# A change to a kernel

A Trainium2 kernel in Tile. Each change is traced through the code before it is run; then its result is given, and at the end why.

## The inputs

From the reference program:

~~~python
D_MODEL = 2048
BATCH = 1
SEQ = 256
DEPTH = 2
HEAD_DIM = 128
HA = 8
GA = 2
RA = HA // GA
HB = 8
WIN = 128
BLK = 128
GRID_W = 64
NA_KH = 8
NA_KW = 16
ROT_DIM = HEAD_DIM // 4
ROPE_THETA = 500000.0
D_FF = 5632
CONV_W = 3
EPS = 1e-6
NEG_INF = -1e30
QA_W = HA * HEAD_DIM
KA_W = GA * HEAD_DIM
QB_W = HB * HEAD_DIM
IN_SIZES = (QA_W, KA_W, KA_W, QB_W, QB_W, QB_W, D_MODEL, D_MODEL)
IN_COLS = QA_W + 2 * KA_W + 3 * QB_W + 2 * D_MODEL
kernel_name = "hybrid_window_gqa_neighbourhood_convffn_adaln"
_drawn_inputs = setup_inputs
def setup_inputs(seed: int = 0) -> dict:
    key = jax.random.key(seed)
    ks = jax.random.split(key, 22)
    def nrm(k, shape, scale):
        return jax.random.normal(k, shape, jnp.float32) * scale
    L, D = DEPTH, D_MODEL
    return {
        "x": nrm(ks[0], (BATCH, SEQ, D), 1.0),
        "c": nrm(ks[1], (BATCH, D), 1.0),
        "ada_w": nrm(ks[2], (L, D, 6 * D), 0.5 * D ** -0.5),
        "ada_b": nrm(ks[3], (L, 6 * D), 0.02),
        "norm_mix": 1.0 + nrm(ks[4], (L, D), 0.05),
        "norm_ffn": 1.0 + nrm(ks[5], (L, D), 0.05),
        "w_in": nrm(ks[6], (L, D, IN_COLS), D ** -0.5),
        "qn_a": 1.0 + nrm(ks[7], (L, HEAD_DIM), 0.05),
        "kn_a": 1.0 + nrm(ks[8], (L, HEAD_DIM), 0.05),
        "qn_b": 1.0 + nrm(ks[9], (L, HEAD_DIM), 0.05),
        "kn_b": 1.0 + nrm(ks[10], (L, HEAD_DIM), 0.05),
        "sink_a": nrm(ks[11], (L, HA), 1.0),
        "rel_bias_b": nrm(ks[12], (L, HB, 2 * NA_KH - 1, 2 * NA_KW - 1), 0.5),
        "w_proj_a": nrm(ks[13], (L, QA_W, D), QA_W ** -0.5),
        "w_proj_b": nrm(ks[14], (L, QB_W, D), QB_W ** -0.5),
        "w_out": nrm(ks[15], (L, D, D), D ** -0.5),
        "w_up": nrm(ks[16], (L, D, 2 * D_FF), D ** -0.5),
        "conv_w": nrm(ks[17], (L, CONV_W, 2 * D_FF), CONV_W ** -0.5),
        "conv_b": nrm(ks[18], (L, 2 * D_FF), 0.02),
        "w_down": nrm(ks[19], (L, D_FF, D), D_FF ** -0.5),
    }
def setup_inputs(seed=0):
    import zlib
    import numpy as np
    out = dict(_drawn_inputs(seed))
    spreads = {}
    factors = {'norm_mix': 8.0,
     'qn_a': 8.0,
     'kn_a': 8.0,
     'qn_b': 8.0,
     'kn_b': 8.0,
     'sink_a': 8.0,
     'conv_b': 7.016}
    for name, (base, spread) in spreads.items():
        noise = np.random.default_rng([zlib.crc32(name.encode()), seed]).standard_normal(out[name].shape)
        drawn = base * np.exp(spread * noise) if base else spread * noise
        out[name] = __import__('jax').numpy.asarray(drawn.astype(out[name].dtype))
    for name, factor in factors.items():
        out[name] = (out[name] * factor).astype(out[name].dtype)
    return out
~~~

## The kernel

This version passes the check below. Parts that the changes do not touch are left out, as marked.

~~~python
from collections import deque
from contextlib import ExitStack, nullcontext
import concourse.bass as bass
import concourse.tile as tile
from concourse import mybir
from concourse._compat import with_exitstack
from concourse.masks import make_identity
F32 = mybir.dt.float32
F32R = mybir.dt.float32r
AF = mybir.ActivationFunctionType
ALU = mybir.AluOpType
AX = mybir.AxisListType
P = 128
L = 2
D = 2048
S = 256
KC = D // P
HEAD = 128
HA, GA, HB = 8, 2, 8
ROT = HEAD // 4
HALF = ROT // 2
FF = 5632
FC = FF // P
EPS = 1e-6
# ... lines 25 to 38 stand in the diff
        parts.append(([range(a, e) for a, e in zip(at, ends)], range(gat, gend)))
        at, gat = ends, gend
    return parts
FIRST_TURN = 3
OUT_TURNS = [range(0, FIRST_TURN)] + [[mo] for mo in range(FIRST_TURN, KC)]
ADA_PLAN_0 = [(38, 32), (58, 48), (76, 66), (84, 70), (98, 80), (108, 80), (231, 143)]
ADA_PLAN_1 = [(8, 143), (76, 166), (84, 168), (99, 176), (108, 176), (128, 184), (142, 192)]
FIRST_RATE = [1.1, 0.85, 0.7]
ENDING = 15
WARM_IN = [8, 12, 6]
OWN = {2: "o", 3: "o", 4: "b1"}
AHEAD = 2
LATE = 3
BARE = [8, 12]
# ... lines 53 to 58 stand in the diff
ADA_ORDER = [i for part in ADA_ORDER for i in part]
def block_stream(l):
    seq = []
    bare = BARE[0] if l else 0
    if l:
        for kc in range(KC):
            seq += [("w_in", kc, GATE_A // P + mo) for mo in range(SIDE)]
        for mo in range(SIDE, bare):
            seq += [("w_in", kc, GATE_A // P + mo) for kc in range(KC)]
    for parts, gates in k_parts(l):
        for g, part in zip(QKV_GROUPS, parts):
            for kc in part:
                seq += [("w_in", kc, g // P + j) for j in range(4)]
        for mo in range(bare, KC):
            seq += [("w_in", kc, GATE_A // P + mo) for kc in gates]
    for mo in range(KC):
        seq += [("w_proj_a", kc, mo) for kc in range(HA)]
    for mo in range(KC):
        seq += [("w_in", kc, GATE_B // P + mo) for kc in range(KC)]
    for mo in range(KC):
        seq += [("w_proj_b", kc, mo) for kc in range(HB)]
    for mos in OUT_TURNS:
        seq += [("w_out", kc, mo) for kc in range(KC) for mo in mos]
    for gi, chunks in enumerate(FF_GROUPS):
        cols = [c + h * FC for c in chunks for h in range(2)]
        if gi == 0:
            for kc in range(KC):
                seq += [("w_up", kc, m) for m in cols[:SIDE]]
            cols = cols[SIDE:]
        for m in cols:
            seq += [("w_up", kc, m) for kc in range(KC)]
        for mos in OUT_TURNS:
            seq += [("w_down", kc, mo) for kc in chunks for mo in mos]
    return seq
OFF, ROW = 48, 64
STREAMS = [block_stream(l) for l in range(L)]
UB = 16
NU = len(STREAMS[0]) // UB
NA = len(ADA_ORDER)
@with_exitstack
def encoder(ctx: ExitStack, tc: tile.TileContext, a: dict, out: bass.AP):
    nc = tc.nc
    pool = lambda name, bufs, **kw: ctx.enter_context(tc.tile_pool(name=name, bufs=bufs, **kw))
    skips = []
    def skip(n, p=None):
        skips.append((p or pool(f"skip{len(skips)}", 1)).tile([P, n // 4], F32, name=f"skip{len(skips)}"))
        nc.vector.memset(skips[-1][:], 0.0)
    const = pool("const", 1)
    lay = pool("lay", 2)
    rawp = pool("raw", 4)
# ... lines 109 to 115 stand in the diff
    ident = const.tile([P, P], F32, name="ident")
    make_identity(nc, ident[:])
    mean = const.tile([P, 1], F32, name="mean")
    nc.vector.memset(mean[:], 1.0 / D)
    mhalf = const.tile([P, 8], F32, name="mhalf")
    nc.vector.memset(mhalf[:], -0.5)
    eps = const.tile([P, 1], F32, name="eps")
    nc.vector.memset(eps[:], EPS)
    def load(src, shape, name, p=const, **kw):
        t = p.tile(shape, F32, name=name, **kw)
        nc.sync.dma_start(t[:], src)
        return t
    cact = const.tile([P, D], F32, name="cact")
    nc.sync.dma_start(cact[:1], a["c"])
    one = sm.tile([1, P], F32, name="one", tag="one", bufs=1)
    nc.vector.memset(one[:], 1.0)
    for i in range(0, D, 512):
        cb = ax.tile([P, 512], F32, name="cb", tag="ax")
        nc.tensor.matmul(cb[:], one[:], cact[:1, i : i + 512], start=True, stop=True)
        nc.scalar.activation(out=cact[:, i : i + 512], in_=cb[:], func=AF.Silu)
    x = const.tile([P, KC, S], F32, name="x")
    skip(64, const)
    skip(224)
    sp = pool("s", 1)
    def place(tag, n, dt, name):
        return sp.tile([P, n, S], dt, name=name, tag=tag)
    def chunks_of(p, tag, room, name, n=None):
        n = n or room
        t = p.tile([P, room * 2 * S], F32R, name=name, tag=tag)
        at = [2 * S * k + (ROW - OFF if k == n - 1 < room - 1 else 0) for k in range(n)]
        return [t[:, i : i + 2 * S].rearrange("p (a s) -> p a s", a=2) for i in at]
    def led(name):
        t = hp.tile([P, KC * 2 * S + OFF], F32R, name=name, tag="h")
        at = [0] + [OFF + 2 * S * k for k in range(1, KC)]
        return [t[:, i : i + 2 * S].rearrange("p (a s) -> p a s", a=2) for i in at]
    def paired(dt, name):
        t = ev.tile([P, 2 * S + ROW], dt, name=name, tag="u", bufs=2)
        return t[:, ROW - OFF : ROW - OFF + 2 * S].rearrange("p (a s) -> p a s", a=2)
    mods, amods, nrms, done = {}, {}, {}, {0: 0, 1: 0}
    own = {}
    def ada(l):
        mod = lay.tile([P, 96], F32, name=f"mod{l}", tag="mod")
        ab = load(a["ab"][l], [P, 96], f"ab{l}", lay, tag="ab")
        nrm = load(a["nrm"][l], [P, 2, KC], f"nrm{l}", lay, tag="nrm")
        amod = lay.tile([P, 2, KC], F32, name=f"amod{l}", tag="amod")
        mods[l], amods[l] = mod, amod
        for n, i in enumerate(ADA_ORDER):
            if l == 0 and n in OWN:
# ... lines 164 to 167 left out
                raw = t[:, KC // 2 * k : KC // 2 * (k + 1)].rearrange("p k s -> p (k s)")
            else:
                raw = rawp.tile([P, D], F32, name=f"aw{l}_{n}", tag="raw")
# ... lines 171 to 175 left out
            part, kc = divmod(i, KC)
# ... lines 177 to 184 left out
    class Paced:
# ... lines 186 to 189 left out
        def add(self, gen, rate, late=0.0):
# ... lines 191 to 214 left out
    def unit(l, u):
        raw = rawp.tile([P, UB * P], F32, name=f"w{l}_{u}", tag="raw")
# ... lines 217 to 219 left out
        at = OFF if streamed else 0
# ... lines 221 to 229 left out
    def feature_block(ps, hl, j, act, first, last):
        hi, lo = hl[:, 0, j * P : (j + 1) * P], hl[:, 1, j * P : (j + 1) * P]
        out = ps[:, : act[0].shape[-1]]
        nc.tensor.matmul(out, hi, act[0], start=first, stop=False)
        nc.tensor.matmul(ps[:, :S], hi, act[1], start=False, stop=False)
        nc.tensor.matmul(out, lo, act[0], start=False, stop=last)
    class Stream:
        def __init__(self, l):
            self.l, self.u, self.at = l, 0, UB
            self.halves = None
            self.ahead = deque()
        def prefetch(self, n):
            for _ in range(n):
# ... lines 243 to 246 left out
        def next_block(self):
            if self.at == UB:
# ... lines 249 to 252 left out
                self.u, self.at = self.u + 1, 0
            j = self.at
            self.at += 1
            return self.halves[j // 8], j % 8
        def features(self, acts, evacs, late=None, at={}):
            pss = [mm.tile([P, 512], F32, name=f"ps{self.l}_{self.u}_{self.at}_{m}", tag="mm") for m in range(len(evacs))]
            for i, act in enumerate(acts):
                if late and i == len(acts) - LATE:
                    late()
                if i in at:
                    at[i]()
                for ps in pss:
                    hl, j = self.next_block()
                    feature_block(ps, hl, j, (act[:, 0], act[:, 1]) if not isinstance(act, tuple) else act, i == 0, i == len(acts) - 1)
                    if self.at == UB:
# ... lines 268 to 270 left out
        def tokens(self, h, kcs):
            pss = [mm.tile([P, 512], F32, name=f"ps{self.l}_{self.u}_t{t}", tag="mm") for t in range(2)]
            for kc in kcs:
                for _ in range(4):
                    hl, j = self.next_block()
                j -= 3
                hi, lo = hl[:, 0, j * P : (j + 4) * P], hl[:, 1, j * P : (j + 4) * P]
                for t, ps in enumerate(pss):
                    xh, xl = (h[kc][:, i, t * P : (t + 1) * P] for i in range(2))
                    nc.tensor.matmul(ps[:], xh, hi, start=kc == kcs[0], stop=False)
                    nc.tensor.matmul(ps[:], xh, lo, start=False, stop=False)
                    nc.tensor.matmul(ps[:], xl, hi, start=False, stop=kc == kcs[-1])
# ... lines 283 to 291 stand in the diff
            for _ in range(n):
                tc.keep_in_program_order(nc.tensor.matmul(ps[:, :P], ident[:], ident[:], start=True, stop=True))
    class Squares:
        def __init__(self, name):
# ... lines 296 to 302 stand in the diff
            if mo == KC - 1:
                self.last = sq
        def total(self, i, src):
            for t in range(2):
                tc.keep_in_program_order(
                    nc.tensor.matmul(self.ps[:, i, t : t + 1], src[:, t * P : (t + 1) * P], mean[:], start=True, stop=True)
                )
        def first(self):
            self.total(0, self.acc)
            self.head = sm.tile([P, 2], F32, name="nsa", tag="nsa")
            nc.vector.tensor_scalar(out=self.head[:], in0=self.ps[:, 0], scalar1=EPS, scalar2=None, op0=ALU.add)
    def rsqrt(dst, src, n, k):
        nc.vector.tensor_scalar(out=src, in0=src, scalar1=1.0 / n, scalar2=EPS, op0=ALU.mult, op1=ALU.add)
        nc.gpsimd.tensor_tensor(out=dst, in0=src, in1=mhalf[:, :k], op=ALU.pow)
    def spread(rs, warmth=0):
        rb = ax.tile([P, 512], F32, name="rb", tag="ax")
        for t in range(2):
            tc.keep_in_program_order(
                nc.tensor.transpose(rb[:, t * P : (t + 1) * P], rs[:, t : t + 1].broadcast_to([P, P]), ident[:])
            )
        warm(warmth)
        rbs = ev.tile([P, S], F32, name="rbs", tag="sqa", bufs=1)
        nc.scalar.copy(rbs[:], rb[:, :S])
        return rbs
    def roots(ss):
# ... lines 328 to 349 stand in the diff
            if w:
                n, homes = 4, ["a", "b0", "b1", "y0", "y1", "y2"]
            else:
                n, homes = 5, ["a", "b0", "b1"]
            self.half = 320 if w else 288
            self.chunks = []
            for tag in homes + ["qn"]:
                size, k = {"a": (12, n), "b": (12, n), "y": (4, 1), "q": (4, 1)}[tag[0]]
                home, kw = (at, {"bufs": 1}) if tag == "qn" else (sp, {})
                t = home.tile([P, size * S], F32R, name=f"bare{l}_{w}_{tag}", tag=tag, **kw)
                for i in range(k):
                    off = 2 * self.half * i + (0 if self.chunks else ROW - OFF)
                    c = t[:, off : off + 2 * self.half].rearrange("p (a s) -> p a s", a=2)
                    self.chunks.append((c[:, 0, : S + 2], c[:, 1, :S]))
            assert len(self.chunks) == KC
        def add(self, kc):
            need(self.l, 48 * self.w + 2 * kc + 2)
# ... lines 367 to 376 stand in the diff
            self.sums.total(1, self.sums.last)
            ss = sm.tile([P, 2], F32, name="nss", tag="nss")
            nc.vector.tensor_tensor(out=ss[:], in0=self.sums.head[:], in1=self.sums.ps[:, 1], op=ALU.add)
            self.rs = roots(ss)
        def roots(self):
            self.rbs = spread(self.rs)
            self.h = led(f"h{self.l}_{self.w}")
            self.steps = normed(self.l, self.w, self.h, self.rbs)
# ... lines 385 to 395 stand in the diff
        n = heads * HEAD
        ss = sm.tile([P, 8], F32, name="qss", tag="qss")
        for t, ps in enumerate(pss):
            sq = at.tile([P, 512], F32, name="qsq", tag="qsq", bufs=1)
            nc.scalar.activation(out=sq[:, :n], in_=ps[:, cols : cols + n], func=AF.Square)
            nc.vector.tensor_reduce(
                out=ss[:, t * heads : (t + 1) * heads], in_=sq[:, :n].rearrange("p (h d) -> p h d", d=HEAD), axis=AX.X, op=ALU.add
            )
        rs = sm.tile([P, 8], F32, name="qrs", tag="qrs")
        rsqrt(rs[:, : 2 * heads], ss[:, : 2 * heads], HEAD, 2 * heads)
        def norm():
            qn = at.tile([P, 2, 4, HEAD], F32, name="qn", tag="qn", bufs=1)
            for t, ps in enumerate(pss):
                nc.vector.tensor_tensor(
                    out=qn[:, t, :heads],
                    in0=ps[:, cols : cols + n].rearrange("p (h d) -> p h d", d=HEAD),
                    in1=rs[:, t * heads : (t + 1) * heads].unsqueeze(2).broadcast_to([P, heads, HEAD]),
                    op=ALU.mult,
                )
            if rot is not None:
                x1, x2 = qn[:, :, :heads, :HALF], qn[:, :, :heads, HALF:ROT]
                tab = [rot[:, i].unsqueeze(2).broadcast_to([P, 2, heads, HALF]) for i in range(4)]
                tm = []
                for i in range(2):
                    z = ev.tile([P, S], F32, name=f"rt{i}", tag="z")
                    z = z[:].rearrange("p (i t h d) -> p i t h d", i=2, t=2, h=4)
                    tm += [z[:, 0, :, :heads], z[:, 1, :, :heads]]
                for i, src in enumerate((x1, x2, x2, x1)):
                    nc.vector.tensor_tensor(out=tm[i], in0=src, in1=tab[i], op=ALU.mult)
                nc.vector.tensor_tensor(out=x1, in0=tm[0], in1=tm[1], op=ALU.subtract)
                nc.vector.tensor_tensor(out=x2, in0=tm[2], in1=tm[3], op=ALU.add)
            bg.defer(lambda: turn(qn))
        def turn(qn):
            for t in range(2):
                ps = ax.tile([P, 4, P], F32, name="qtp", tag="ax")
                for h in range(heads):
                    nc.tensor.transpose(ps[:, h], qn[:, t, h], ident[:])
                nc.scalar.activation(
                    out=dst[:, :, t * P : (t + 1) * P], in_=ps[:, :heads], func=AF.Identity, scale=gain
# ... lines 435 to 437 left out
    def attend(qT, kT, v, mask, scale, sink, o):
        sc = ax.tile([P, 2, S], F32, name="sc", tag="ax")
        for t in range(2):
            nc.tensor.matmul(sc[:, t], qT[:, t * P : (t + 1) * P], kT, start=True, stop=True)
        p = at.tile([P, 2, S], F32, name="p", tag="p")
        m = sm.tile([P, 2], F32, name="m", tag="m")
        for t in range(2):
            nc.vector.tensor_tensor_reduce(
                out=p[:, t], in0=sc[:, t], in1=mask[:, t], scale=scale, scalar=-3.0e38 if sink is None else sink,
                op0=ALU.add, op1=ALU.max, accum_out=m[:, t : t + 1],
            )
        nm = sm.tile([P, 2], F32, name="nm", tag="nm")
        nc.vector.tensor_scalar(out=nm[:], in0=m[:], scalar1=-1.0, scalar2=None, op0=ALU.mult)
        den = sm.tile([P, 2], F32, name="den", tag="den")
        for t in range(2):
            nc.scalar.activation(out=p[:, t], in_=p[:, t], func=AF.Exp, bias=nm[:, t : t + 1], accum_out=den[:, t : t + 1])
        if sink is not None:
            es = sm.tile([P, 2], F32, name="es", tag="es")
            nc.scalar.activation(out=es[:], in_=nm[:], func=AF.Exp, bias=sink)
            nc.vector.tensor_tensor(out=den[:], in0=den[:], in1=es[:], op=ALU.add)
        ri = sm.tile([P, 2], F32, name="ri", tag="ri")
        nc.vector.reciprocal(out=ri[:], in_=den[:])
# ... lines 460 to 465 stand in the diff
                nc.tensor.transpose(tp[:, k, t * P : (t + 1) * P], p[:, t, k * P : (k + 1) * P], ident[:])
        pT = at.tile([P, 2, S], F32, name="pT", tag="pT", bufs=1)
        nc.scalar.copy(pT[:], tp[:])
        yield
# ... lines 470 to 475 stand in the diff
    def urgent(yes):
        return tc.high_priority() if yes else nullcontext()
    def drain(gen):
        for _ in gen:
            pass
    gens = {0: ada(0), 1: ada(1)}
    def ada_all():
        yield from gens[0]
        yield from gens[1]
    adas = ada_all()
    def plan(l, u):
        corners = (ADA_PLAN_0, ADA_PLAN_1)[l]
        for (u0, n0), (u1, n1) in zip(corners, corners[1:]):
            if u0 <= u <= u1:
                while sum(done.values()) < n0 + (n1 - n0) * (u - u0) // (u1 - u0):
                    next(adas)
# ... lines 492 to 504 stand in the diff
    mean_sq = sm.tile([P, 2], F32, name="ms_in", tag="nsa")
    with tc.high_priority():
        acc = place("y0", 4, F32, "sq_in")
        for i in range(0, KC, 4):
            sq = acc if i == 0 else place(f"y{1 + i // 4 % 2}", 4, F32, f"sq_in{i}")
            if i // 4 % 2:
                nc.vector.tensor_tensor(out=sq[:], in0=x[:, i : i + 4], in1=x[:, i : i + 4], op=ALU.mult)
            else:
                nc.scalar.activation(out=sq[:], in_=x[:, i : i + 4], func=AF.Square)
            if i:
                nc.vector.tensor_tensor(out=acc[:], in0=acc[:], in1=sq[:], op=ALU.add)
        for n in (2, 1):
            nc.vector.tensor_tensor(out=acc[:, :n], in0=acc[:, :n], in1=acc[:, n : 2 * n], op=ALU.add)
        warm(WARM_IN[0])
        ps = ax.tile([P, 2], F32, name="ss_in", tag="ss", bufs=1)
        for t in range(2):
            tc.keep_in_program_order(
                nc.tensor.matmul(ps[:, t : t + 1], acc[:, 0, t * P : (t + 1) * P], mean[:], start=True, stop=True)
            )
# ... lines 524 to 532 stand in the diff
        sink = load(a["sink"][l], [P, HA], f"sink{l}", lay, tag="sink")
        cw = load(a["cw"][l], [P, 2 * FC, 4], f"cw{l}", lay, tag="cw", bufs=1)
        nc.vector.tensor_scalar(out=gains[:, 2:3], in0=gains[:, 2:3], scalar1=SCALE, scalar2=None, op0=ALU.mult)
        rots = []
        for w in range(2):
            rot = lay.tile([P, 4, 2, HALF], F32, name=f"rot{l}_{w}", tag=f"rot{w}")
            for i, (f, g) in enumerate(((0, 0), (1, 1), (0, 1), (1, 0))):
                nc.vector.tensor_tensor(
                    out=rot[:, i], in0=cs[:, f],
                    in1=rg[:, w, g * HALF : (g + 1) * HALF].unsqueeze(1).broadcast_to([P, 2, HALF]), op=ALU.mult,
                )
            rots.append(rot)
        return gains, sink, cw, rots
    for l in range(L):
        st = Stream(l) if l == 0 else nxt
        mod = mods.get(l)
# ... lines 549 to 558 stand in the diff
        ya = place("o", 16, F32, f"ya{l}")
# ... lines 560 to 567 stand in the diff
                st.features(bare.chunks, [bare_gate(mo)])
            bg.finish(bare.steps)
            h = bare.h
        packs = [place("a", 12, F32, f"packA{l}"), place("b0", 12, F32, f"packB{l}_0"), place("b1", 12, F32, f"packB{l}_1")]
        kTa, qTa = packs[0][:, 0:3:2], packs[0][:, 4:12]
        def va(k, g):
            return packs[0][:, 2 * k + 1, g * HEAD : (g + 1) * HEAD]
        ready, heads = [0], [0]
        oA, oB = [], []
        def head_a(i):
            g = i // (HA // GA)
            if i >= 6:
                oA.append(paired(F32R, f"oA{l}_{i}"))
            elif i % 2 == 0:
                o = place(("y0", "y1", "y2")[i // 2], 4, F32R, f"oA{l}_{i}")
                oA.extend((o[:, :2], o[:, 2:]))
            yield
            yield from attend(
                qTa[:, i], kTa[:, g], lambda k: va(k, g), tables[0], SCALE, sink[:, i : i + 1], lambda: oA[i],
            )
# ... lines 588 to 599 stand in the diff
                o = place("a", 12, F32R, f"oB{l}_{hb}")
                oB.extend(o[:, 2 * i : 2 * i + 2] for i in range(6))
            elif hb == 6:
                oB.extend(chunks_of(sp, "b0", 6, f"oB{l}_{hb}", 2))
            return oB[hb]
        def attention():
            todo = [(3, head_a, i) for i in range(HA)] + [(6 + 3 * (i // 4), head_b, i) for i in range(HB)]
            live = []
            while todo or live:
                for head in list(live):
                    if next(head, bg) is bg:
                        live.remove(head)
                        heads[0] += 1
                if todo and ready[0] >= todo[0][0]:
                    live.append(todo[0][1](todo[0][2]))
                    next(live[-1])
                    todo.pop(0)
                yield
        job = attention()
        def attended(n):
            while heads[0] < n:
                next(job)
# ... lines 622 to 628 stand in the diff
            if l == 0:
                bg.pace(job0, FIRST_RATE[pi])
            for g, part in enumerate(groups):
                have_h(part)
                pss = st.tokens(h, part)
                if pi == max(0, len(parts) - 2) and g == 0:
                    gains, sink, cw, rots = small(l)
                dst = packs[g // 3][:, 4 * (g % 3) : 4 * (g % 3) + 4]
                rows = dst.rearrange("p (t a) s -> p t (a s)", t=2)
                if not last or pi > 0:
                    for t, ps in enumerate(pss):
                        if pi == 0:
                            nc.scalar.copy(rows[:, t], ps[:])
                        else:
                            nc.vector.tensor_tensor(out=rows[:, t], in0=ps[:], in1=rows[:, t], op=ALU.add)
                    pss = [rows[:, t] for t in range(2)]
# ... lines 645 to 648 left out
                vcol = {0: GA * HEAD, 4: 0, 7: 0}.get(g)
                if vcol is not None and pi == 0:
                    for t in range(2):
                        nc.scalar.copy(rows[:, t, vcol:], pss[t][:, vcol:])
                if g == 0:
                    qk_rows(pss, GA, rots[1], gains[:, 1:2], kTa, have)
                elif g < 3:
                    qk_rows(pss, 4, rots[0], gains[:, 0:1], dst, have)
                elif vcol is None:
                    qk_rows(pss, 4, None, gains[:, 3:4] if g in (3, 6) else gains[:, 2:3], dst, have)
                else:
                    have()
                if g == 2:
                    bg.add(job, ATT[l])
            have_h(gates)
            for mo in range(BARE[0] if l else 0, KC):
                def gate_a(ps):
                    src = ps
                    if pi > 0:
# ... lines 668 to 681 stand in the diff
        for tag in ("y0", "y1", "y2"):
            t = place(tag, 4, F32, f"gb{l}_{tag}")
            gb += [t[:, i] for i in range(4)]
        for i in range(2):
            t = paired(F32, f"gb{l}_{i}")
# ... lines 687 to 693 stand in the diff
        bg.finish(job)
        merged = led(f"merged{l}")
# ... lines 696 to 704 stand in the diff
            nc.vector.scalar_tensor_tensor(out=x[:, mo], in0=ps, scalar=gt, in1=x[:, mo], op0=ALU.mult, op1=ALU.add)
        sums = Squares(f"ssm{l}")
        bare = Bare(l, 1, sums)
        need(l, 48)
        ms = merged
        def out_evac(mo):
            def evac(ps):
                residual(ps, mo, 2)
                sums.add(mo)
                bare.add(mo)
            return evac
        for mos in OUT_TURNS:
            end = mos[0] == KC - 1
# ... lines 718 to 721 left out
        def conv(ps, ch, u):
            w = cw[:, ch]
            nc.scalar.activation(out=u, in_=ps, func=AF.Identity, scale=w[:, 1:2], bias=w[:, 3:4])
            for j, to, of in ((0, slice(1, S), slice(0, S - 1)), (2, slice(0, S - 1), slice(1, S))):
                nc.vector.scalar_tensor_tensor(
                    out=u[:, to], in0=ps[:, of], scalar=w[:, j : j + 1], in1=u[:, to], op0=ALU.mult, op1=ALU.add
                )
        for gi, chunks in enumerate(FF_GROUPS):
            acts = []
            homes = [(tag, n) for tag, n in (("a", 12), ("b0", 12), ("b1", 12))] if gi % 2 else [("o", 16), ("y0", 4), ("y1", 4), ("y2", 4)]
            def act_of(c):
                while len(acts) <= c - chunks[0]:
                    tag, n = homes.pop(0)
                    acts.extend(chunks_of(sp, tag, n // 2, f"act{l}_{gi}_{tag}", min(n // 2, len(chunks) - len(acts))))
                return acts[c - chunks[0]]
            sil = {}
            def level(ps):
                if ps.shape[-1] == S:
                    return ps
                z, sh = bare.level(ps)
                nc.scalar.activation(out=z[:], in_=z[:], func=AF.Identity, bias=sh[:, :1])
                return z[:]
            def g_evac(ps, c):
                u = sil[c] = paired(F32, "u")
                conv(level(ps), c, u[:, 0])
                nc.scalar.activation(out=u[:, 0], in_=u[:, 0], func=AF.Silu)
            def v_evac(ps, c):
                u = sil.pop(c)
                conv(level(ps), FC + c, u[:, 1])
                nc.vector.tensor_tensor(out=u[:, 1], in0=u[:, 1], in1=u[:, 0], op=ALU.mult)
# ... lines 752 to 755 left out
            for cs in sets:
                fns = [lambda p, e=e, c=c: e(p, c) for c in cs for e in (g_evac, v_evac)]
                src = bare.chunks if gi == 0 and cs[0] < BARE[1] // 2 else bare.h
# ... lines 759 to 791 left out
        if l < L - 1:
            bare = over
def kernel(**inputs):
# ... lines 795 to 800 left out
    for l in range(L):
        views = {m: inp[m][l].reshape(inp[m].shape[1] // P, P, -1, P) for m in mats}
        flat = ws[l]
        for i, (m, kc, mo) in enumerate(block_stream(l)):
# ... lines 805 to 808 left out
    one = np.ones((L, ROT), np.float32)
# ... lines 810 to 819 left out
    cs = np.stack([np.cos(ang), np.sin(ang)], 0).astype(np.float32).reshape(2, 2, P, HALF).transpose(2, 0, 1, 3)
    i = np.arange(S)
    maskA = np.where(np.abs(i[:, None] - i[None, :]) <= 128, 0.0, NEG).astype(np.float32)
    maskA = maskA.reshape(2, P, S).transpose(1, 0, 2)
    rows, col = i // GRID_W, i % GRID_W
# ... lines 825 to 828 left out
    bias = inp["rel_bias_b"][:, :, dr, dc]
    bias[:, :, ~seen] = np.float32(NEG)
    bias = bias.reshape(L, HB, 2, P, S).transpose(0, 1, 3, 2, 4)
# ... lines 832 to 855 left out
~~~

## The check

Each version is built for the chip and then run in the instruction-level simulator with its race detector on. The run must end, and the outputs must be finite and agree with the reference within bounds. A version can fail by a data race, a semaphore race, a deadlock, NaN or inf, wrong values, a read of memory that it has not written, or a refusal by the build. The simulator fills memory that was never written with NaN and refuses most reads of bytes that still belong to an earlier tile. Tile gives a tile its slot at its first write; tiles of one tag take their slots in the order in which the code first writes them, while other ready work may be reordered; a deadlock over slots is found when the kernel is built. The race detector takes semaphore waits and drains, with what follows from them, as order. Queue order serves between TensorE's matmuls and transposes, except in the row-tile case below; on another engine it does not order a compute instruction's write after an earlier compute instruction's read, whatever the distance. It also counts as data races, when nothing orders them, two engines on one PSUM bank and 32-partition quadrant, reads included; two matmuls from different row tiles of one tiling mode into one bank and quadrant; and two Pool instructions in which different Q7 cores both read or both write the same 16 partitions, the cores being counted from each operand's start partition. A wait on an engine's compute instruction covers its earlier compute instructions. Most reads of SBUF or PSUM bytes last written under another tensor's name are refused, padding included.

## Change 1, to the kernel above

~~~diff
--- before.py
+++ after.py
@@ -25,14 +25,23 @@
 NEG = -1e30
 SCALE = HEAD ** -0.5
 GRID_W, NA_KH, NA_KW = 64, 8, 16
+ROWS, BAND = S // GRID_W, NA_KW // 2
+BANDS = GRID_W // BAND
+EDGE = ROWS * BAND
+NEAR = P + EDGE
 QKV_GROUPS = [1024, 0, 512, 2560, 3584, 1536, 3072, 4096, 2048]
 GATE_A, GATE_B = 4608, 6656
 FF_SIZES = [14, 17, 13]
 FF_GROUPS = [list(range(sum(FF_SIZES[:i]), sum(FF_SIZES[: i + 1]))) for i in range(3)]
-K_ENDS = [
-    [([2, 2, 2, 3, 3, 4, 4, 4, 4], 6), ([8, 8, 9, 10, 10, 11, 10, 10, 12], 13), ([KC] * 9, KC)],
-    [([KC] * 9, KC)],
-]
+K_ENDS = [[([2, 2, 2, 3, 3, 4, 4, 4, 4], 6), ([8, 8, 9, 10, 10, 11, 10, 10, 12], 13), ([KC] * 9, KC)], [([KC] * 9, KC)]]
+def natural(z, own=True):
+    if own:
+        return z.rearrange("p (r b c) -> p r b c", r=ROWS, c=BAND)
+    return z.rearrange("p (b r c) -> p r b c", r=ROWS, c=BAND)
+def banded(z, own=True):
+    if own:
+        return z.rearrange("p (b r c) -> p b r c", r=ROWS, c=BAND)
+    return z.rearrange("p (r b c) -> p b r c", r=ROWS, c=BAND)
 def k_parts(l):
     parts, at, gat = [], [0] * len(QKV_GROUPS), 0
     for ends, gend in K_ENDS[l]:
@@ -53,6 +62,13 @@
 SIDE = 4
 SQUARES_AT, ROOTS_AT = 2, 6
 H_RATE = [2.7, 1.7]
+TANH = 0
+LAG = 1
+BIAS_ACT = 0
+XR = 2
+GAP = 0
+PB = 2
+RB = 3
 ATT = [1.288, 0.4]
 ATT_B = [0.21, 0.21]
 ADA_ORDER = [[p * KC + k for k in range(KC) for p in ps] for ps in ((0, 1), (2,), (3, 4), (5,))]
@@ -109,7 +125,7 @@
     hlp = pool("hl", 4)
     hp = pool("h", 1)
     ev = pool("ev", 3)
-    at = pool("at", 2)
+    at = pool("at", PB)
     sm = pool("sm", 3)
     mm = pool("mm", 4, space=bass.MemoryType.PSUM)
     ax = pool("ax", 3, space=bass.MemoryType.PSUM)
@@ -283,9 +299,25 @@
                 if self.at == UB:
                     self.tick()
             return pss
-    def split(dst, src):
-        nc.scalar.copy(dst[:, 0], src)
-        nc.vector.tensor_tensor(out=dst[:, 1], in0=src, in1=dst[:, 0].bitcast(F32), op=ALU.subtract)
+    def split(dst, src, scale=None):
+        if scale is None:
+            nc.scalar.copy(dst[:, 0], src)
+            nc.vector.tensor_tensor(out=dst[:, 1], in0=src, in1=dst[:, 0].bitcast(F32), op=ALU.subtract)
+            return
+        nc.scalar.activation(out=dst[:, 0], in_=src, func=AF.Identity, scale=scale)
+        nc.vector.scalar_tensor_tensor(
+            out=dst[:, 1], in0=src, scalar=scale, in1=dst[:, 0].bitcast(F32), op0=ALU.mult, op1=ALU.subtract
+        )
+    def half_tanh(dst, src, **kw):
+        if not TANH:
+            nc.scalar.activation(out=dst, in_=src, func=AF.Sigmoid, **kw)
+            return
+        nc.scalar.activation(out=dst, in_=src, func=AF.Tanh, scale=0.5, **kw)
+    def gated(dst, half, src):
+        if not TANH:
+            nc.vector.tensor_tensor(out=dst, in0=src, in1=half, op=ALU.mult)
+            return
+        nc.vector.scalar_tensor_tensor(out=dst, in0=half, scalar=1.0, in1=src, op0=ALU.add, op1=ALU.mult)
     def warm(n):
         if n:
             ps = ax.tile([P, 512], F32, name="warm", tag="ax")
@@ -296,7 +328,7 @@
             self.acc = ev.tile([P, S], F32, name="sqa", tag="sqa", bufs=1)
             self.ps = ax.tile([P, 2, 2], F32, name=name, tag="ss", bufs=1)
         def add(self, mo):
-            sq = self.acc if mo == 0 else ev.tile([P, S], F32, name="sq", tag="r")
+            sq = self.acc if mo == 0 else ev.tile([P, S], F32, name="sq", tag="r", bufs=RB)
             nc.scalar.activation(out=sq[:], in_=x[:, mo], func=AF.Square)
             if 0 < mo < KC - 1:
                 nc.vector.tensor_tensor(out=self.acc[:], in0=self.acc[:], in1=sq[:], op=ALU.add)
@@ -328,22 +360,40 @@
         rs = sm.tile([P, 2], F32, name="nrs", tag="nrs")
         nc.gpsimd.tensor_tensor(out=rs[:], in0=ss[:], in1=mhalf[:, :2], op=ALU.pow)
         return rs
-    def normed(l, w, h, rbs):
+    def normed(l, w, h, rbs, xrs=None):
         mod, amod = mods[l], amods[l]
         for kc in range(KC):
             t = ev.tile([P, S], F32, name="ht", tag="z")
             sh = mod[:, 3 * w * KC + kc : 3 * w * KC + kc + 1]
-            nc.vector.scalar_tensor_tensor(
-                out=t[:], in0=x[:, kc], scalar=amod[:, w, kc : kc + 1], in1=rbs[:], op0=ALU.mult, op1=ALU.mult
-            )
-            nc.scalar.activation(out=h[kc][:, 0], in_=t[:], func=AF.Identity, bias=sh)
-            nc.vector.scalar_tensor_tensor(
-                out=h[kc][:, 1], in0=t[:], scalar=sh, in1=h[kc][:, 0].bitcast(F32), op0=ALU.add, op1=ALU.subtract
-            )
+            gain = amod[:, w, kc : kc + 1]
+            if w == 0:
+                if xrs:
+                    src = xrs[kc]
+                else:
+                    src = t[:]
+                    nc.vector.tensor_tensor(out=banded(t[:]), in0=banded(x[:, kc], False), in1=banded(rbs[:], False), op=ALU.mult)
+                nc.scalar.activation(out=t[:], in_=src, func=AF.Identity, scale=gain, bias=sh)
+                split(h[kc], t[:])
+            else:
+                nc.vector.scalar_tensor_tensor(out=t[:], in0=x[:, kc], scalar=gain, in1=rbs[:], op0=ALU.mult, op1=ALU.mult)
+                nc.scalar.activation(out=h[kc][:, 0], in_=t[:], func=AF.Identity, bias=sh)
+                nc.vector.scalar_tensor_tensor(
+                    out=h[kc][:, 1], in0=t[:], scalar=sh, in1=h[kc][:, 0].bitcast(F32), op0=ALU.add, op1=ALU.subtract
+                )
             yield
     def first_h(h):
         rbs = spread(roots(mean_sq), WARM_IN[2])
-        yield from normed(0, 0, h, rbs)
+        homes = [place(tag, 4, F32, f"xr_{tag}") for tag in ("y0", "y1", "y2")] + [at.tile([P, 4, S], F32, name="xr_qn", tag="qn", bufs=1)]
+        xrs = [homes[kc // 4][:, kc % 4] for kc in range(KC)]
+        steps = normed(0, 0, h, rbs, xrs)
+        for kc in range(KC):
+            for k in range(XR) if kc == 0 else [kc + XR - 1]:
+                if k < KC:
+                    nc.vector.tensor_tensor(
+                        out=banded(xrs[k]), in0=banded(x[:, k], False), in1=banded(rbs[:], False), op=ALU.mult
+                    )
+            next(steps)
+            yield
     class Bare:
         def __init__(self, l, w, sums):
             self.l, self.w, self.sums = l, w, sums
@@ -367,10 +417,16 @@
             c, scale = self.chunks[kc], amods[self.l][:, self.w, kc : kc + 1]
             sh = mods[self.l][:, 3 * self.w * KC + kc : 3 * self.w * KC + kc + 1]
             hi, lo = c
-            nc.scalar.activation(out=hi[:, :S], in_=x[:, kc], func=AF.Identity, scale=scale)
-            nc.vector.scalar_tensor_tensor(
-                out=lo, in0=x[:, kc], scalar=scale, in1=hi[:, :S].bitcast(F32), op0=ALU.mult, op1=ALU.subtract
-            )
+            if self.w:
+                nc.scalar.activation(out=hi[:, :S], in_=x[:, kc], func=AF.Identity, scale=scale)
+                nc.vector.scalar_tensor_tensor(
+                    out=lo, in0=x[:, kc], scalar=scale, in1=hi[:, :S].bitcast(F32), op0=ALU.mult, op1=ALU.subtract
+                )
+            else:
+                z = ev.tile([P, S], F32, name="xs", tag="z")
+                nc.scalar.activation(out=banded(z[:]), in_=banded(x[:, kc], False), func=AF.Identity, scale=scale)
+                nc.scalar.copy(hi[:, :S], z[:])
+                nc.vector.tensor_tensor(out=lo, in0=z[:], in1=hi[:, :S].bitcast(F32), op=ALU.subtract)
             nc.scalar.copy(hi[:, S : S + 1], sh)
             nc.vector.tensor_tensor(out=hi[:, S + 1 :], in0=sh, in1=hi[:, S : S + 1].bitcast(F32), op=ALU.subtract)
         def squares(self):
@@ -385,11 +441,16 @@
             bg.add(self.steps, H_RATE[self.w])
         def at(self):
             return {SQUARES_AT: self.squares, ROOTS_AT: self.roots}
-        def level(self, ps):
+        def level(self, ps, scale=1.0):
             z = ev.tile([P, S], F32, name="lev", tag="z")
             sh = sm.tile([P, 3], F32, name="lsh", tag="lsh")
-            nc.scalar.activation(out=sh[:, 1:], in_=ps[:, S : S + 2], func=AF.Copy, accum_out=sh[:, :1])
-            nc.vector.tensor_tensor(out=z[:], in0=ps[:, :S], in1=self.rbs[:], op=ALU.mult)
+            nc.scalar.activation(out=sh[:, 1:], in_=ps[:, S : S + 2], func=AF.Copy, scale=scale, accum_out=sh[:, :1])
+            if self.w:
+                nc.vector.tensor_tensor(out=z[:], in0=ps[:, :S], in1=self.rbs[:], op=ALU.mult)
+            else:
+                nc.vector.tensor_tensor(
+                    out=banded(z[:]), in0=banded(ps[:, :S]), in1=banded(self.rbs[:], False), op=ALU.mult
+                )
             return z, sh
     def qk_rows(pss, heads, rot, gain, dst, then):
         cols = 0
@@ -460,6 +521,8 @@
         for t in range(2):
             nc.scalar.activation(out=p[:, t], in_=p[:, t], func=AF.Copy, scale=ri[:, t : t + 1])
         yield
+        for _ in range(GAP):
+            yield
         tp = ax.tile([P, 2, S], F32, name="tp", tag="ax")
         for k in range(2):
             for t in range(2):
@@ -470,6 +533,60 @@
         po = ax.tile([P, 512], F32, name="po", tag="ax")
         for k in range(2):
             nc.tensor.matmul(po[:, :S], v(k), pT[:, k], start=k == 0, stop=k == 1)
+        o = o()
+        nc.scalar.copy(o[:, 0], po[:, :S])
+        nc.vector.tensor_tensor(out=o[:, 1], in0=po[:, :S], in1=o[:, 0].bitcast(F32), op=ALU.subtract)
+    def attend_near(qT, kT, v, mask, o):
+        at_k = [0, S - NEAR]
+        sc = ax.tile([P, 2, S], F32, name="sc", tag="ax")
+        for t in range(2):
+            nc.tensor.matmul(
+                sc[:, t, :NEAR], qT[:, t * P : (t + 1) * P], kT[:, at_k[t] : at_k[t] + NEAR], start=True, stop=True
+            )
+        p = at.tile([P, 2 * NEAR], F32, name="p", tag="p")
+        flat, p = p, p[:].rearrange("p (t n) -> p t n", t=2)
+        m = sm.tile([P, 2], F32, name="m", tag="m")
+        for t in range(2):
+            nc.vector.tensor_tensor_reduce(
+                out=p[:, t], in0=sc[:, t, :NEAR], in1=mask[:, t], scale=1.0, scalar=-3.0e38,
+                op0=ALU.add, op1=ALU.max, accum_out=m[:, t : t + 1],
+            )
+        nm = sm.tile([P, 2], F32, name="nm", tag="nm")
+        nc.vector.tensor_scalar(out=nm[:], in0=m[:], scalar1=-1.0, scalar2=None, op0=ALU.mult)
+        den = sm.tile([P, 2], F32, name="den", tag="den")
+        for t in range(2):
+            nc.scalar.activation(
+                out=p[:, t, :NEAR], in_=p[:, t, :NEAR], func=AF.Exp, bias=nm[:, t : t + 1], accum_out=den[:, t : t + 1]
+            )
+        ri = sm.tile([P, 2], F32, name="ri", tag="ri")
+        nc.vector.reciprocal(out=ri[:], in_=den[:])
+        for t in range(2):
+            nc.scalar.activation(out=p[:, t, :NEAR], in_=p[:, t, :NEAR], func=AF.Copy, scale=ri[:, t : t + 1])
+        yield
+        for _ in range(GAP):
+            yield
+        tp = ax.tile([P, 512], F32, name="tp", tag="ax")
+        near = [slice(P // 2, P), slice(0, P // 2)]
+        for t in range(2):
+            nc.tensor.transpose(tp[:, t * P : (t + 1) * P], p[:, t, t * EDGE : t * EDGE + P], ident[:])
+        for t in range(2):
+            k = P if t == 0 else NEAR + EDGE - P
+            nc.tensor.transpose(
+                tp[:, 2 * P + t * P // 2 : 2 * P + (t + 1) * P // 2], flat[near[t], k : k + P], ident[near[t], near[t]]
+            )
+        pT = at.tile([P, 2, S], F32, name="pT", tag="pT", bufs=1)
+        pT = pT[:].rearrange("p a s -> p (a s)")
+        nc.scalar.copy(pT[:, : 3 * P], tp[:, : 3 * P])
+        yield
+        po = ax.tile([P, 512], F32, name="po", tag="ax")
+        for t in range(2):
+            nc.tensor.matmul(po[:, t * P : (t + 1) * P], v(t), pT[:, t * P : (t + 1) * P], start=True, stop=False)
+        for t in range(2):
+            keys = slice(0, EDGE) if t == 0 else slice(P - EDGE, P)
+            nc.tensor.matmul(
+                po[:, (t + 1) * P // 2 : (t + 2) * P // 2], v(1 - t)[keys], pT[keys, 2 * P + t * P // 2 : 2 * P + (t + 1) * P // 2],
+                start=False, stop=True,
+            )
         o = o()
         nc.scalar.copy(o[:, 0], po[:, :S])
         nc.vector.tensor_tensor(out=o[:, 1], in0=po[:, :S], in1=o[:, 0].bitcast(F32), op=ALU.subtract)
@@ -492,13 +609,17 @@
     def need(l, n):
         while done[l] < n:
             next(adas)
+    hs_done = [0]
     def ada_and_h(steps):
         for kc in range(KC):
             while done[0] < 2 * kc + 1:
                 next(adas)
                 yield
             next(adas)
+            if LAG:
+                yield
             next(steps)
+            hs_done[0] = kc + 1
             yield
     for i in range(0, KC, 4):
         nc.sync.dma_start(x[:, i : i + 4], a["xT"][:, i : i + 4])
@@ -524,9 +645,23 @@
         warm(WARM_IN[1])
         nc.scalar.activation(out=mean_sq[:], in_=ps[:], func=AF.Identity, bias=eps[:])
     tables = []
+    PERM_BIAS = lambda o, i: nc.scalar.copy(o, i) if BIAS_ACT else nc.gpsimd.tensor_copy(o, i)
+    def by_bands(to, src):
+        for b in range(BANDS):
+            half, i = divmod(b * EDGE, P)
+            for h in range(2):
+                rows = src[h].rearrange("(r q) n -> r q n", r=ROWS // 2)[:, b * BAND : (b + 1) * BAND]
+                nc.sync.dma_start(to(half)[i + h * EDGE // 2 : i + (h + 1) * EDGE // 2], rows)
     def small(l):
         if l == 0:
-            tables.extend((load(a["maskA"], [P, 2, S], "maskA"), load(a["cs"], [P, 2, 2, HALF], "cs")))
+            mask, cs = const.tile([P, 2, S], F32, name="maskA"), const.tile([P, 2, 2, HALF], F32, name="cs")
+            raw = at.tile([P, 2, S], F32, name="mask_in", tag="p")
+            by_bands(lambda t: raw[:, t], a["maskA"].rearrange("p h s -> h p s"))
+            for f in range(2):
+                by_bands(lambda t: cs[:, f, t], a["cs"].rearrange("p f h d -> f h p d")[f])
+            for t in range(2):
+                nc.scalar.copy(banded(mask[:, t]), banded(raw[:, t], False))
+            tables.extend((mask, cs))
         cs = tables[1]
         gains = load(a["gains"][l], [P, 4], f"gains{l}", lay, tag="gains")
         rg = load(a["rg"][l], [P, 2, ROT], f"rg{l}", lay, tag="rg")
@@ -549,10 +684,10 @@
         if l == 0:
             h = led("h0_0")
             job0 = ada_and_h(first_h(h))
-            while done[0] < 2:
+            while hs_done[0] < 1:
                 next(job0)
             st.prefetch(1)
-            while done[0] < 2 * K_ENDS[0][0][0][0]:
+            while hs_done[0] < K_ENDS[0][0][0][0]:
                 next(job0)
             mod = mods[0]
             bg.add(job0, FIRST_RATE[0])
@@ -560,8 +695,8 @@
         if l:
             def bare_gate(mo):
                 def evac(ps):
-                    z, sh = bare.level(ps)
-                    nc.scalar.activation(out=ya[:, mo], in_=z[:], func=AF.Sigmoid, bias=sh[:, :1])
+                    z, sh = bare.level(ps, 0.5 if TANH else 1.0)
+                    half_tanh(ya[:, mo], z[:], bias=sh[:, :1])
                 return evac
             st.features(bare.chunks, [bare_gate(mo) for mo in range(SIDE)], at=bare.at())
             for mo in range(SIDE, BARE[0]):
@@ -588,12 +723,16 @@
         def head_b(hb):
             b, i = packs[1 + hb // 4], hb % 4
             v = b[:, 4:8].rearrange("p (t a) s -> p t (a s)", t=2)
-            bias = at.tile([P, 2, S], F32, name="bias", tag="bias", bufs=1)
-            nc.sync.dma_start(bias[:], a["bias"][l, hb])
+            raw = at.tile([P, 2, S], F32, name="bias_in", tag="biasr", bufs=1)
+            by_bands(lambda t: raw[:, t], a["bias"][l, hb].rearrange("p h k -> h p k"))
+            bias = at.tile([P, 2, NEAR], F32, name="bias", tag="bias", bufs=1)
+            for t in range(2):
+                PERM_BIAS(
+                    bias[:, t].rearrange("p (b r c) -> p b r c", r=ROWS, c=BAND), banded(raw[:, t], False)[:, t * (BANDS - 5) : t * (BANDS - 5) + 5]
+                )
             yield
-            yield from attend(
-                b[:, 8 + i], b[:, i], lambda k: v[:, k, i * HEAD : (i + 1) * HEAD], bias, 1.0, None,
-                lambda: oB_of(hb),
+            yield from attend_near(
+                b[:, 8 + i], b[:, i], lambda k: v[:, k, i * HEAD : (i + 1) * HEAD], bias, lambda: oB_of(hb),
             )
         def oB_of(hb):
             if hb == 0:
@@ -622,7 +761,7 @@
         hs = h
         parts = k_parts(l)
         def have_h(part):
-            while l == 0 and done[0] < 2 * part.stop:
+            while l == 0 and hs_done[0] < part.stop:
                 next(job0)
         for pi, (groups, gates) in enumerate(parts):
             last = pi == len(parts) - 1
@@ -668,14 +807,14 @@
                         nc.vector.tensor_tensor(out=ya[:, mo], in0=ps, in1=ya[:, mo], op=ALU.add)
                         src = ya[:, mo]
                     if last:
-                        nc.scalar.activation(out=ya[:, mo], in_=src, func=AF.Sigmoid)
+                        half_tanh(ya[:, mo], src)
                     elif pi == 0:
                         nc.scalar.copy(ya[:, mo], ps)
                 st.features([hs[k] for k in gates], [gate_a])
         attended(HA)
         for mo in range(KC):
             def proj_a(ps):
-                nc.vector.tensor_tensor(out=ya[:, mo], in0=ps, in1=ya[:, mo], op=ALU.mult)
+                gated(ya[:, mo], ya[:, mo], ps)
             st.features(oA, [proj_a])
         bg.pace(job, ATT_B[l])
         gb = []
@@ -687,7 +826,7 @@
             gb += [t[:, 0], t[:, 1]]
         def gate_b(mo):
             def evac(ps):
-                nc.scalar.activation(out=gb[mo], in_=ps, func=AF.Sigmoid)
+                half_tanh(gb[mo], ps)
             return evac
         for mo in range(KC):
             st.features(hs, [gate_b(mo)])
@@ -696,9 +835,11 @@
         for mo in range(KC):
             def merge(ps):
                 z = ev.tile([P, S], F32, name="m", tag="z")
-                nc.vector.tensor_tensor(out=z[:], in0=ps, in1=gb[mo], op=ALU.mult)
+                gated(z[:], gb[mo], ps)
                 nc.vector.tensor_tensor(out=z[:], in0=z[:], in1=ya[:, mo], op=ALU.add)
-                split(merged[mo], z[:])
+                hi, lo = (natural(merged[mo][:, i]) for i in range(2))
+                nc.scalar.copy(hi, natural(z[:], False))
+                nc.vector.tensor_tensor(out=lo, in0=natural(z[:], False), in1=hi.bitcast(F32), op=ALU.subtract)
             st.features(oB, [merge])
         def residual(ps, mo, part):
             gt = mod[:, part * KC + mo : part * KC + mo + 1]
~~~

### Trace

1. Hunks, in order.
- Constants: ROWS = 4, BAND = 8, BANDS = 8, EDGE = 32, NEAR = 160; views `natural`, `banded`.
- Knobs: TANH 0, LAG 1, BIAS_ACT 0, XR 2, GAP 0, PB 2, RB 3. `at` keeps 2 slots, tag "r" keeps 3.
- `split` gains an unused scale; `half_tanh` and `gated` reduce to Sigmoid and mult.
- `normed` with w = 0 writes banded token order; `first_h` stages `xrs` in tags y0, y1, y2, qn.
- `Bare.add` and `level` band their tokens for w = 0 (tag z).
- New `attend_near`: PSUM `sc`, `tp`, `po` (tag ax), `p` [128, 320], `pT`.
- `hs_done` replaces `done[0]` as the pacing count.
- `by_bands` DMAs; `mask_in` in tag p; `cs` loaded banded.
- `head_b`: new tag biasr [128,2,256], bias shrinks to [128,2,160], GpSimd copy.
- `merge` writes `merged` back in natural order.

2. Token permutation. Natural index is 64r + 8b + c, banded index is 32b + 8r + c. `banded(z)` and `banded(z, False)` are both indexed [b, r, c], so the write at 32b+8r+c takes the value at 64r+8b+c. In `merge`, `natural(merged)` and `natural(z, False)` are both indexed [r, b, c], which inverts it. h, ya, gb, oA, oB are all banded between these two points. In `level` for w = 0, `ps` is already banded (from `banded(z[:])` in `add`) and `rbs` is natural, read with `False`. Each view has three free dims; the orders agree.

3. `by_bands` by hand. `src[h]` holds tokens 128h + p, p = 64r' + q, so grid row 2h + r'. b = 0: half 0, i = 0, h = 0 writes partitions 0..15, h = 1 writes 16..31. b = 5: half 1, i = 32, partitions 32..47 and 48..63. b = 7: half 1, i = 96, up to 127. Destination offset 16h + 8r' + c equals 8(2h + r') + c, the banded position. All 128 partitions of both halves are written. Source is [2, 8, n] against a [16, n] destination; element counts match (16·256 for mask and bias, 16·16 for cs). The Trainium skill does not say whether unequal dim splits build; left as a risk.

4. Bias window. t = 0 takes key bands 0..4 (`0:5`), t = 1 bands 3..7 (`3:8`). `at_k` = [0, 96]: keys 0..159 and 96..255, the same bands. Query band 3 (columns 24..31) with a 16-wide window reaches column 38 at most, inside band 4; band 4 reaches down to 24, band 3. The lines computing `seen` are left out. The copy runs on GpSimd, SBUF to SBUF, 128 partitions from 0 on both operands, so each core keeps its own 16 partitions. `raw` is fully written by 16 DMAs before it.

5. Pacing. `hs_done[0] = kc + 1` follows `next(steps)`, so `have_h` returns only once h[kc] is traced. In `first_h`, kc = 0 writes xrs[0], xrs[1]; kc = 7 writes xrs[8]; kc = 14 writes xrs[15]; kc = 15 gives k = 16, skipped. Each is written before `normed` reads it. Does `xr_qn` collide with `qn` (bufs=1)? Its first write is at kc = 11 and its last read at kc = 15. Pass 1 already needs h[11] at its last group (end 12); `qk_rows` runs after lines 645 to 648, left out, and in the last pass g = 0 calls `have_h` up to 16 first. `sq_in` in y0..y2 is read before `mean_sq`, hence before the `xr` tiles are written.

6. `tp` writes. `tp` [128, 512] fp32 is one bank. Main transposes: `p[:, 0, 0:128]` to columns 0..127, `p[:, 1, 32:160]` (keys 128..255) to 128..255. Edge transposes: t = 0, k = 128, `flat[64:128, 128:256]` to columns 256..319; t = 1, k = 160+32−128 = 64, `flat[0:64, 64:192]` to columns 320..383. All of flat 0..319 was written by `tensor_tensor_reduce`, so reads are covered. The output rows used later: t = 0 rows 0..31 are keys 128..159; t = 1 rows 96..127 are flat 160..191, keys 96..127. The values are right, and `pT[:, :384]` is fully written before its reads.

7. Row tiles in `tp`. The Trainium skill (TensorE: Matmul & The Clock Gate) states that a transpose is a matmul and that the row of the tile position is where the operands start in SBUF. `flat[near[0]]` and `ident[near[0], near[0]]` start at partition 64 with 64 rows; `flat[near[1]]` starts at partition 0 with 64 rows. Both have 128 output partitions. So these are two 64-row tiles of the same tiling mode, rows 64 and 0, issued back to back into the same bank on all four quadrants. Is there a wait between them? Their columns are disjoint, neither reads the other's output, no instruction stands between them in the loop, and both write one tile `tp`. Tile gives two TensorE instructions on a bank queue order only. The Trainium skill (PSUM — Partial Sum Buffer) says different row tiles cannot access one bank together and software must synchronise them; the check counts this as a data race. It arises at the first `head_b`, layer 0.

8. `po` matmuls. t = 0 with `start=True` clears bits over the bank and writes columns 0..127. t = 1 with `start=True` targets the same bank, all four quadrants, and clears the bits again, setting only 128..255. The edge matmul t = 0 then writes `po[:, 64:128]` with `start=False`: bits clear, so it overwrites. Queries 64..127 lose the contribution of keys 0..127 and keep only keys 128..159. t = 1 writes `po[:, 128:192]`, bits set, and adds correctly. On a chip this gives wrong values on every schedule.

9. Edge matmuls, row tiles again. `v(1)[0:32]` with `pT[0:32]` is a 32-row tile at row 0; `v(0)[96:128]` with `pT[96:128]` is a 32-row tile at row 96. Both write bank `po`, all quadrants, columns 64..127 and 128..191, with nothing between: a second conflict of the kind in step 7. Start partition 96 is among the allowed positions 0/32/64/96, so the operands are legal.

10. Space and slots. Tag biasr adds 2048 B per partition, bias drops from 2048 to 1280 B: +768 B net; the total cannot be formed with pools left out. PSUM tag ax still takes one bank per tile, three tiles per head as in `attend`. `mask_in` takes a p slot in `small(0)` and is released by the two `banded(mask[:, t])` copies before attention starts.

11. Weighing. A build refusal (DMA shapes of step 3, space, or the half-height transpose) would come first but is only possible. The row-tile conflict of step 7 is certain by the detector's rule and is met during the run, ahead of steps 8 and 9. The forecast is a data race on bank `tp` between the two edge transposes, with wrong values behind it.

Verdict before the run: it fails with a data race (chance of passing: 3 in 100).

### Result

The version failed with a data race.

~~~text
PsumBankConflict: PSUM bank conflict (core 0): PE WRITE(tp_3099) and the earlier PE WRITE(tp_3099) both use PSUM bank 6, partitions 0-31, and nothing orders them: the earlier instruction is PE instruction #1828 and engine PE is only synchronized with PE instructions through #1778. PSUM collision: two Tensor Engine matmuls from different row tiles (stationary operands at SBUF partitions 64 and 0, tiling mode 64x128) write the same PSUM bank quadrant (partitions 0-127 and 0-127) without ordering. The PE array runs different row tiles of one tiling mode concurrently; on trn2 this is NRT error 1004 (PSUM_COLLISION) at 4 or more fp32 columns per matmul and silently wrong sums at 1-2 columns.
Prior Instruction I-3102 :  PE Matmult out=[dt.float32@tp_3099_set+256:[[512, 128], [1, 64]]] in=[dt.float32@ident_85_set+8256:[[128, 64], [1, 64]], dt.float32@p_2974_set+20608:[[320, 64], [1, 128]]] start_tensor_calc=True stop_tensor_calc=True is_transpose=True tile_size=(64, 128) tile_position=(64, 0) 
Current Instruction I-3103 :  PE Matmult out=[dt.float32@tp_3099_set+320:[[512, 128], [1, 64]]] in=[dt.float32@ident_85_set:[[128, 64], [1, 64]], dt.float32@p_2974_set+64:[[320, 64], [1, 128]]] start_tensor_calc=True stop_tensor_calc=True is_transpose=True tile_size=(64, 128) tile_position=(0, 0)  update:S[PE_49]+=16
~~~

## Trying a fix

Step 7 found it: I-3102, earlier, and I-3103 are the edge transposes, at tile positions (64, 0) and (0, 0), writing tp_3099 in bank 6. Steps 8 and 9 find the `po` faults. Zero-padded full-height blocks and one accumulation group cure all three without extra banks.

~~~diff
--- before.py
+++ after.py
@@ -544,10 +544,11 @@
                 sc[:, t, :NEAR], qT[:, t * P : (t + 1) * P], kT[:, at_k[t] : at_k[t] + NEAR], start=True, stop=True
             )
-        p = at.tile([P, 2 * NEAR], F32, name="p", tag="p")
-        flat, p = p, p[:].rearrange("p (t n) -> p t n", t=2)
+        p = at.tile([P, 2, S], F32, name="p", tag="p")
+        nc.vector.memset(p[:].rearrange("p t s -> p (t s)")[:, NEAR : 2 * S - NEAR], 0.0)
+        near = [p[:, t, at_k[t] : at_k[t] + NEAR] for t in range(2)]
         m = sm.tile([P, 2], F32, name="m", tag="m")
         for t in range(2):
             nc.vector.tensor_tensor_reduce(
-                out=p[:, t], in0=sc[:, t, :NEAR], in1=mask[:, t], scale=1.0, scalar=-3.0e38,
+                out=near[t], in0=sc[:, t, :NEAR], in1=mask[:, t], scale=1.0, scalar=-3.0e38,
                 op0=ALU.add, op1=ALU.max, accum_out=m[:, t : t + 1],
             )
@@ -557,35 +558,23 @@
         for t in range(2):
             nc.scalar.activation(
-                out=p[:, t, :NEAR], in_=p[:, t, :NEAR], func=AF.Exp, bias=nm[:, t : t + 1], accum_out=den[:, t : t + 1]
+                out=near[t], in_=near[t], func=AF.Exp, bias=nm[:, t : t + 1], accum_out=den[:, t : t + 1]
             )
         ri = sm.tile([P, 2], F32, name="ri", tag="ri")
         nc.vector.reciprocal(out=ri[:], in_=den[:])
         for t in range(2):
-            nc.scalar.activation(out=p[:, t, :NEAR], in_=p[:, t, :NEAR], func=AF.Copy, scale=ri[:, t : t + 1])
+            nc.scalar.activation(out=near[t], in_=near[t], func=AF.Copy, scale=ri[:, t : t + 1])
         yield
         for _ in range(GAP):
             yield
-        tp = ax.tile([P, 512], F32, name="tp", tag="ax")
-        near = [slice(P // 2, P), slice(0, P // 2)]
-        for t in range(2):
-            nc.tensor.transpose(tp[:, t * P : (t + 1) * P], p[:, t, t * EDGE : t * EDGE + P], ident[:])
-        for t in range(2):
-            k = P if t == 0 else NEAR + EDGE - P
-            nc.tensor.transpose(
-                tp[:, 2 * P + t * P // 2 : 2 * P + (t + 1) * P // 2], flat[near[t], k : k + P], ident[near[t], near[t]]
-            )
+        tp = ax.tile([P, 2, S], F32, name="tp", tag="ax")
+        for k in range(2):
+            for t in range(2):
+                nc.tensor.transpose(tp[:, k, t * P : (t + 1) * P], p[:, t, k * P : (k + 1) * P], ident[:])
         pT = at.tile([P, 2, S], F32, name="pT", tag="pT", bufs=1)
-        pT = pT[:].rearrange("p a s -> p (a s)")
-        nc.scalar.copy(pT[:, : 3 * P], tp[:, : 3 * P])
+        nc.scalar.copy(pT[:], tp[:])
         yield
         po = ax.tile([P, 512], F32, name="po", tag="ax")
-        for t in range(2):
-            nc.tensor.matmul(po[:, t * P : (t + 1) * P], v(t), pT[:, t * P : (t + 1) * P], start=True, stop=False)
-        for t in range(2):
-            keys = slice(0, EDGE) if t == 0 else slice(P - EDGE, P)
-            nc.tensor.matmul(
-                po[:, (t + 1) * P // 2 : (t + 2) * P // 2], v(1 - t)[keys], pT[keys, 2 * P + t * P // 2 : 2 * P + (t + 1) * P // 2],
-                start=False, stop=True,
-            )
+        for k in range(2):
+            nc.tensor.matmul(po[:, :S], v(k), pT[:, k], start=k == 0, stop=k == 1)
         o = o()
         nc.scalar.copy(o[:, 0], po[:, :S])
~~~

All transposes and value matmuls in `attend_near` now use 128 rows, and `po` is cleared once. Scores, softmax and bias keep their 160 keys. The memset covers flat columns 160 to 351, exactly between the two windows, so no NaN is transposed. `mask_in` already sizes tag p at 512 columns, so space does not grow. The main risk is a numerical or ordering fault in later code that the first stop hid. Chance of passing: 88 in 100.

The patched version passed the check.

The run confirms that the patched version builds, ends without a race and agrees with the reference; it was not run on a chip. The patch cures the `tp` conflict and rewrites both `po` places, though no run tested those hunks alone. It gives up the half-height transposes and the narrow value matmuls, which again take all 256 keys for all 256 queries as in `attend`, and adds a memset per head. The 160-key scores, mask and softmax stay.

## Why change 1 failed

The rule that decides the case is in the Trainium skill (PSUM — Partial Sum Buffer): different row tiles of one tiling mode may not write one bank and quadrant unsynchronised, even at disjoint columns. A chip would be harmed too: that page reports error 1004 from 4 fp32 columns up, and each edge transpose writes 64.

Before the change, `head_b` went through `attend`, whose transposes all take 128 partitions. They are one row tile, where queue order suffices.

The trace in hindsight. The forecast of the trace was right, and steps 6 and 7 decided it. Step 10 miscounts: tag biasr adds 2048 B per partition and bias drops by 768 B, so the net is +1280 B, not +768 B; the slip did not touch the forecast. The result settles the build doubts of steps 3, 10 and 11: the `by_bands` DMA shapes, the space and the half-height transpose all built. Step 4's window reach rested on the left-out `seen` lines, and step 5's `qn` slot order on left-out lines before `qk_rows`; the patched version keeps both and passes. The faults of steps 8 and 9 were never reached, since the failing run stopped earlier, and the patched version rewrites both places.

To carry over. When a change slices matmul or transpose operands to part of the partitions, list each instruction's start partition and output bank. Two different row tiles of one tiling mode writing one bank and quadrant need a wait or an explicit drain between them, even at disjoint columns; separate PSUM tiles or, as in the patch, full-height operands avoid the pair.
